# A change to a kernel

A Trainium2 kernel in raw Bass. Each change is traced through the code before it is run; then its result is given, and at the end why.

## The inputs

From the reference program:

~~~python
D_MODEL = 1024
BATCH = 1
SEQ = 512
DEPTH = 2
MEM_LEN = 256
N_BRANCH = 4
CHUNK = 64
EPS = 1e-6
MLSTM_HEADS = 4
MLSTM_HD = D_MODEL // (N_BRANCH * MLSTM_HEADS)
MLSTM_W = MLSTM_HEADS * MLSTM_HD
CONV_WIDTH = 4
GLA_HEADS = 4
GLA_DK = D_MODEL // (2 * N_BRANCH * GLA_HEADS)
GLA_DV = D_MODEL // (N_BRANCH * GLA_HEADS)
GLA_QK_W = GLA_HEADS * GLA_DK
GLA_V_W = GLA_HEADS * GLA_DV
GLA_RANK = 16
GLA_TAU = 16.0
S5_GROUP = 16
S5_GROUPS = D_MODEL // (N_BRANCH * S5_GROUP)
S5_W = S5_GROUPS * S5_GROUP
S5_STATE = 64
S5_DT_MIN = 0.001
S5_DT_MAX = 0.1
HGRN_HEADS = 4
HGRN_DK = D_MODEL // (N_BRANCH * HGRN_HEADS)
HGRN_W = HGRN_HEADS * HGRN_DK
XATTN_HEADS = 4
XATTN_HD = D_MODEL // XATTN_HEADS
MLP_HIDDEN = 4 * D_MODEL
MIX_SPLIT_WIDTHS = (
    MLSTM_W, MLSTM_W, MLSTM_W, MLSTM_HEADS, MLSTM_HEADS, MLSTM_W,
    GLA_QK_W, GLA_QK_W, GLA_V_W, GLA_RANK, GLA_V_W,
    S5_W,
    HGRN_W, HGRN_W, HGRN_W, HGRN_W,
    N_BRANCH * D_MODEL,
)
~~~

The reference program's inputs, by name, type and shape:

~~~text
x: float32 [1, 512, 1024]
mem: float32 [1, 256, 1024]
norm_mix: float32 [2, 1024]
w_in: float32 [2, 1024, 7192]
mlstm_conv_w: float32 [2, 4, 512]
mlstm_conv_b: float32 [2, 512]
mlstm_i_bias: float32 [2, 4]
mlstm_f_bias: float32 [2, 4]
mlstm_norm: float32 [2, 256]
gla_w_a2: float32 [2, 16, 128]
gla_b_a: float32 [2, 128]
gla_norm: float32 [2, 256]
s5_lam_re: float32 [2, 16, 64]
s5_lam_im: float32 [2, 16, 64]
s5_b_re: float32 [2, 16, 64, 16]
s5_b_im: float32 [2, 16, 64, 16]
s5_c_re: float32 [2, 16, 16, 64]
s5_c_im: float32 [2, 16, 16, 64]
s5_d: float32 [2, 16, 16]
s5_log_step: float32 [2, 16]
s5_w_glu: float32 [2, 256, 512]
s5_b_glu: float32 [2, 512]
hgrn_lb_logits: float32 [2, 256]
hgrn_norm: float32 [2, 256]
w_branch: float32 [2, 4, 256, 1024]
w_out: float32 [2, 1024, 1024]
norm_xattn: float32 [2, 1024]
norm_mem: float32 [2, 1024]
xattn_w_q: float32 [2, 1024, 1024]
xattn_w_kv: float32 [2, 1024, 2048]
xattn_w_o: float32 [2, 1024, 1024]
norm_mlp: float32 [2, 1024]
mlp_w1: float32 [2, 1024, 4096]
mlp_w2: float32 [2, 4096, 1024]
norm_final: float32 [1024]
~~~

## The kernel

This version passes the check below. Parts that the changes do not touch are left out, as marked.

~~~python
from contextlib import ExitStack
import numpy as np
import concourse.bass as bass
from concourse import mybir
F32 = mybir.dt.float32
F32R = mybir.dt.float32r
I32 = mybir.dt.int32
ALU = mybir.AluOpType
ACT = mybir.ActivationFunctionType
P = 128
D = 1024
KC = D // P
# ... lines 13 to 15 left out
CH = 64
NCH = SEQ // CH
TT = SEQ // P
EPS = 1e-6
HD = 64
# ... lines 21 to 26 left out
BW = 256
# ... lines 28 to 31 left out
COL = {}
# ... lines 33 to 56 left out
def shape_constants():
# ... lines 58 to 63 left out
    put("head_mean", (r[:, None] // HD == r[None, :] // HD).astype(np.float32) / HD)
# ... lines 65 to 89 left out
    put("in_pair", np.stack([(r // w) % 2 == n for w in (GDK, HD) for n in range(2)], 1).astype(np.float32))
# ... lines 91 to 99 left out
def block_order():
# ... lines 101 to 107 left out
    order += [("q0", "full"), ("val0", "wide"), ("q1", "full"), ("q2", "full"), ("q3", "full"), ("val1", "wide")]
# ... lines 109 to 116 left out
UNIT, UNITS = {}, []
for _name, _kind in BLOCKS:
    UNIT[_name] = len(UNITS)
    UNITS += [(_name, n) for n in range({"full": 4, "wide": 8, "branch": 1}[_kind])]
# ... lines 121 to 128 left out
def is_last(u):
    name, part = UNITS[u]
    return part == units_of(name) - 1
# ... lines 132 to 154 left out
def build(nc, ins, out):
    (x, mem, norm_mix, w_in, mlstm_conv_w, mlstm_conv_b, mlstm_i_bias, mlstm_f_bias, mlstm_norm, gla_w_a2, gla_b_a,
     gla_norm, s5_lam_re, s5_lam_im, s5_b_re, s5_b_im, s5_c_re, s5_c_im, s5_d, s5_log_step, s5_w_glu, s5_b_glu,
# ... lines 158 to 161 left out
    with ctx:
# ... lines 163 to 191 left out
        SM = sb("small", [P, 64])
# ... lines 193 to 203 left out
        ones64, neg_mask, reset = const("ones"), const("neg"), const("reset")
# ... lines 205 to 216 left out
        MIX = ctx.enter_context(nc.psum_tensor("mix", [P, 4 * 512], F32))
        M = [MIX[:, 512 * b:512 * b + 512] for b in range(4)]
        def bc(ap, axis, n):
# ... lines 220 to 222 left out
            return a.to_broadcast(shape)
# ... lines 224 to 247 left out
        class Mixer:
            def __init__(self, pre, tiles, dk, q, k, v, g, gr, e, xx, att, kt, state, o, sq, gscale, oscale, norm):
# ... lines 250 to 259 left out
                self.S = Rf(state, 2)[:, :tiles * 7 * HD].rearrange("p (j c v) -> p j c v", j=tiles, c=7)
# ... lines 261 to 277 left out
        hg = Mixer("hg", 2, HD, 4, 2, 6, 0, 8, 10, 14, 18, 20, 22, 10, 12, 1.0, 0.5, "hgrn_norm")
        gl = Mixer("gl", 1, GDK, 26, 27, 28, 32, 30, 10, 12, 14, 20, 22, 12, 10, 1.0 / 16.0, GDK ** -0.5, "gla_norm")
        KEYS = {1: [Rf(21, 1), Rf(23, 1)], 2: [Rf(20, 2), Rf(22, 2)]}
        CIN = YR[:, 8:8 + 5, :].rearrange("p a b -> p (a b)")[:, 0:4 * 515].rearrange("p (j t) -> p j t", j=4)
        MV = Rf(5, 2).rearrange("p (t c) -> p t c", t=TT)
# ... lines 283 to 285 left out
        def ones_and_values(rows, t, h):
            one, v = 512 * (8 + 4) + 64, 512 * (8 + 5) + t * BW + HD * h
# ... lines 288 to 291 left out
        MATT = Rf(18, 2).rearrange("p (b c) -> p b c", b=2)
# ... lines 293 to 296 left out
        MC = (HD ** -0.5) / 4.0
        MAW = Rf(32, 1)[:, 0:256].rearrange("p (t c) -> p t c", t=TT)
        MDEC = SM[:, 0:16].rearrange("p (j c) -> p j c", j=2)
# ... lines 300 to 311 left out
        ST = [Rf(12, 2), Rf(14, 2), Rf(18, 2)]
        SX = [Rf(28 + 2 * n, 2).rearrange("p (t n) -> p t n", t=8) for n in range(2)]
        UU = R(26, 2)
        T4 = [Rf(20, 2), Rf(28, 2)]
        GATE_AHEAD = {(2, 1): R(10, 2), (2, 2): R(12, 2), (0, 1): R(30, 2)}
        WGLU = Rf(8, 2).rearrange("p (k c) -> p k c", k=2)
        YS, GE = R(20, 2), R(22, 2)
        CT = YR[:, 4, :].rearrange("p (r c) -> p r c", r=2)
        PW = sb("s5_pw", [P, 2, S5_T + 1, 8])
        PS = sb("s5_small", [P, 24, 8])
        S5T = [sb("s5_tmp", [P, 32]), PS[:, 19:23, :].rearrange("p a b -> p (a b)")]
        s_names = ("prm", "sin_in", "sin_ready", "xp_zero", "xp_ready", "cp_ready", "ct_done", "ct_ready", "bt_done", "bt_ready", "kk_done", "kk_ready",
                   "cl_ready", "u_ready", "w_done", "u4_in", "x_ready", "y_done", "wglu_in", "ys_ready", "sq", "poly", "tanh",
                   "ge_ready", "glu_done", "val_ready")
        ss = {n: sem("s5_" + n) for n in s_names}
        MHhi = YS_R[:, 8:16, :]
        MHlo = YS_R[:, 16:24, :]
        MBASE = Rf(28, 4).rearrange("p (k m) -> p k m", k=KC)
        MMhi = YS_R[:, 28:32, :].rearrange("p a b -> p (a b)").rearrange("p (k m) -> p k m", k=KC)
        MMlo = YS_R[:, 32:36, :].rearrange("p a b -> p (a b)").rearrange("p (k m) -> p k m", k=KC)
        MMX = Rf(16, 4).rearrange("p (k m) -> p k m", k=KC)
        KThi = YS_R[:, 36:40, :].rearrange("p a b -> p (a b)").rearrange("p (k m) -> p k m", k=KC)
        Qhi, Qlo = MG_R, YS_R[:, 16:24, :]
        QUERIES_AT, VALUES_LOW_AT = (8, 12, 14, 16), (10, 18)
        VMhi, VMlo = (YS_R[:, 4 * n:4 * n + 4, :].rearrange("p a b -> p (a b)").rearrange("p (m c) -> p m c", m=2) for n in range(2))
        PB = [Rf(0, 2).rearrange("p (t m) -> p t m", t=TT), Rf(2, 2).rearrange("p (t m) -> p t m", t=TT)]
        PTB = [(YS_R[:, 12 + 2 * n:14 + 2 * n, :], Hlo[:, 2 * n:2 * n + 2, :]) for n in range(2)]
        OThi, OTlo = YS_R[:, 16:24, :], YS_R[:, 24:32, :]
        RC, RN = SM[:, 24:28], SM[:, 28:32]
        AST = PS[:, 0:8, :].rearrange("p a b -> p (a b)").rearrange("p (n t) -> p n t", n=4)
        a_names = ("base_free", "mem_base_in", "mmx", "mm_hi", "mm_ready", "kqv_hi", "kt_ready", "vm_ready", "q_ready", "sc_done", "mx_ready", "p_exp", "p_ready",
                   "pt_done", "pt_hi", "pt_ready", "o_done", "ohi_ready", "osplit_ready")
        at = {n: sem("attn_" + n) for n in a_names}
        def score_pair(h):
            return G[psum_set("o0")[0]] if h == 2 else M[0:2]
        def out_pair(h):
            return M[0:2] if h % 2 else G[psum_set(f"o{h // 2}")[0]]
        APT = M[2:4]
        up_a, up_v, uphi, uplo = sem("up_relu"), sem("up_squared"), sem("up_hi"), sem("up_ready")
        FB = [G[(DEPTH * NBLOCK - 2) % 2], G[(DEPTH * NBLOCK - 1) % 2], M[0:2], M[2:4]]
        UPX = [TH[:, b, :] for b in range(2)]
        NS = R(32)[:, 0, :]
        MHID = [[YS_R[:, 16 * b + 8 * p:16 * b + 8 * p + 8, :] for p in range(2)] for b in range(2)]
        YB = [[YS_R[:, 4 * b:4 * b + 2, :], YS_R[:, 4 * b + 2:4 * b + 4, :]] for b in range(2)]
        BRANCH_AT = {3: 0, 1: 1, 0: 0, 2: 1}
        BRANCH_NO = {3: 0, 1: 1, 0: 2, 2: 3}
        block = ctx.enter_context(nc.Block())
        def chained(eng, chain):
            count = {}
            def do(ins, s=None):
                s = chain if s is None else s
                count[s.name] = count.get(s.name, 0) + 1
                ins.then_inc(s, 1)
                eng.wait_ge(s, count[s.name])
            return do
        def wait_for_place(eng, u):
            layer, unit = divmod(u - RING, NUNIT)
            if is_last(unit):
                n = layer * NBLOCK + BLOCK[UNITS[unit][0]]
                eng.wait_ge(gemm_done[n % 2], 2 * (n // 2) + 2)
            else:
                eng.wait_ge(unit_used, INNER[u - RING])
        def unit_at(u):
            return WR[:, u % RING, :], WHi[:, u % RING, :], WLo[:, u % RING, :]
        @block.sync
        def _(sp):
            sp.dma_start(CO[:, 0:P], consts[:, 0:P]).then_inc(p_x[0], 16)
            for t in range(TT):
                sp.dma_start(R(2 * t, 2).rearrange("p a b -> p (a b)"), x[0, t * P:(t + 1) * P, :]).then_inc(p_x[t], 16)
                if t == 0:
                    sp.wait_ge(p_vec, 1)
# ... lines 383 to 388 stand in the diff
                                  ("s5_b_glu", s5_b_glu)):
                    n = src.shape[1] // P
                    sp.dma_start(stage[PROW[name]:PROW[name] + n, :],
                                 src[l].rearrange("(a b) -> a b", b=P)).then_inc(landed, 16)
                    yield
                sp.dma_start(stage[PROW["mlstm_conv_w"]:PROW["mlstm_conv_w"] + 16, :],
                             mlstm_conv_w[l].rearrange("k (a b) -> (k a) b", b=P)).then_inc(landed, 16)
                yield
                sp.dma_start(stage[PROW["s5_d"]:PROW["s5_d"] + 2, :],
                             s5_d[l].rearrange("(a g) h -> a (g h)", a=2)).then_inc(landed, 16)
                yield
                for name, src in (("s5_lam_re", s5_lam_re), ("s5_lam_im", s5_lam_im)):
                    sp.dma_start(stage[PROW[name]:PROW[name] + 8, :],
                                 src[l].rearrange("(t a) q -> t (a q)", a=2)).then_inc(landed, 16)
                    yield
                for m in range(2):
                    sp.dma_start(stage[PROW[f"lb{m}"]:PROW[f"lb{m}"] + 2, :],
                                 hgrn_lb_logits[m].rearrange("(a b) -> a b", b=P)).then_inc(landed, 16)
                    yield
                sp.dma_start(stage[PROW["norm_final"]:PROW["norm_final"] + 8, :],
                             norm_final.rearrange("(a b) -> a b", b=P)).then_inc(landed, 16)
                yield
                r = PROW["if_bias"]
                sp.dma_start(stage[r:r + 1, 0:4], mlstm_i_bias[l:l + 1, :]).then_inc(landed, 16)
# ... lines 413 to 423 stand in the diff
                    u = L * NUNIT + unit
                    row = part * 2 * P
                    def rows(src, c, r0=0):
                        return src[r0 + row:r0 + row + 2 * P, c:c + BW]
                    if name.startswith("branch"):
                        b, c = int(name[6]), int(name[8])
                        src = w_branch[L][b, :, c * BW:(c + 1) * BW]
                    elif name == "g_qk":
                        src = rows(w_in[L], COL["g_q"])
                    elif name in COL:
                        src = rows(w_in[L], COL[name])
                    elif name.startswith("gate"):
                        src = rows(w_in[L], COL["gates"] + int(name[4]) * D + int(name[6]) * BW)
                    elif name.startswith("val"):
                        src = xattn_w_kv[L][part * P:(part + 1) * P, D + int(name[3]) * 512:D + int(name[3]) * 512 + 512]
                    elif name.startswith("out"):
                        src = rows(w_out[L], int(name[3]) * BW)
                    elif name.startswith("kv"):
                        src = rows(xattn_w_kv[L], int(name[2]) * BW)
                    elif name.startswith("q"):
                        src = rows(xattn_w_q[L], int(name[1]) * BW)
                    elif name.startswith("o"):
                        src = rows(xattn_w_o[L], int(name[1]) * BW)
                    elif name.startswith("up"):
                        src = rows(mlp_w1[L], (4 * int(name[2]) + int(name[4])) * BW)
                    else:
                        src = rows(mlp_w2[L], int(name[6]) * BW, int(name[4]) * D)
                    if u >= RING:
                        wait_for_place(sp, u)
                    if name.startswith("val"):
                        sp.dma_start(WR[:, u % RING, :], src).then_inc(raw_in[u % RING], 16)
                    else:
                        sp.dma_start(WR[:, u % RING, :].rearrange("p (k c) -> p k c", k=2),
                                     src.rearrange("(k p) c -> p k c", p=P)).then_inc(raw_in[u % RING], 16)
                    if u == 12 or (L < DEPTH - 1 and (name, part) == ("up1_0", 0)):
                        nl = L if u == 12 else L + 1
                        for what, wide, to in (("m_i", 8, 0), ("g_a", RANK, 8)):
                            src = w_in[nl][:, COL[what]:COL[what] + wide].rearrange("(k p) c -> p k c", p=P)
                            sp.dma_start(NW[:, :, to:to + wide], src, allow_slow_non_contiguous=True).then_inc(nw_in, 16)
                    if u == 4:
                        sp.dma_start(CO[:, P:], consts[:, P:]).then_inc(p_dma, 16)
                    if u == 8:
                        sp.dma_start(R(20, 4).rearrange("p (t a) b -> p t (a b)", t=2),
                                     mem[0].rearrange("(t p) d -> p t d", p=P)).then_inc(p_rows, 16)
                        sp.dma_start(LM[:, :, :], level_masks.rearrange("p (l c) -> p l c", c=CH)).then_inc(p_rows, 16)
                        sp.wait_ge(p_pe, 1)
                        for _ in param_rows(0, p_rows):
                            pass
                        rows1 = param_rows(1, p_x[1])
                        sp.wait_ge(p_pe, 7)
                    if 9 <= u < 18:
                        for _ in range(3):
                            next(rows1, None)
                    if u == UNIT["gate3_0"]:
                        sp.wait_ge(p_act, 7)
                        sp.dma_start(mem_scratch, YR[:, 0:4, :].rearrange("p a b -> p (a b)")).then_inc(p_out, 16)
                    if unit == 10:
                        if L:
                            sp.wait_ge(ss["kk_done"], L * PER_LAYER["s5_kk_done"])
                        else:
                            sp.wait_ge(p_vec, 2)
                        for g in range(4):
                            sp.dma_start(WA2[32 * g + 8:32 * g + 8 + RANK, :], gla_w_a2[L]).then_inc(params_in, 16)
                        for r, (b, c) in enumerate(((s5_b_re, s5_c_re), (s5_b_im, s5_c_im))):
                            sp.dma_start(BRI[:, r, :, :], b[L].rearrange("(t a) q h -> (a q) t h", a=2)).then_inc(params_in, 16)
                            sp.dma_start(CRI[:, r, :, :], c[L].rearrange("(f g) h q -> (g h) f q", f=2)).then_inc(params_in, 16)
                    if (name, part) in U4_AFTER:
                        i4 = U4_AFTER.index((name, part))
                        if i4 == 0:
                            sp.wait_ge(*of_layer(ss["u_ready"], 2))
                            last_set, last_used = psum_set("branch1_3")
                            sp.wait_ge(gemm_done[last_set], 2 * last_used + 2)
                        for uu in range(S5_T):
                            j = S5_T - 1 - uu
                            src = UU[32 * i4:32 * i4 + 32, :, :].rearrange("p f (j n) -> p f j n", j=S5_T)[:, :, j, :]
                            sp.dma_start(U4[32 * uu:32 * uu + 32, i4::4, :], src).then_inc(ss["u4_in"], 16)
# ... lines 500 to 502 left out
                    if (name, part) == ("branch2_3", 0):
# ... lines 504 to 520 left out
        def _(pe):
            def mm(o, w, a, start=True, stop=True):
                return pe.matmul(o, w, a, start=start, stop=stop, skip_group_check=True)
            def parts(name, hi, lo, kind="fm", n=SEQ, ready=None, ready_at=0):
# ... lines 525 to 527 left out
                u0, units, kcs = first_unit(name), units_of(name), 1 if kind == "wide" else 2
                for un in range(units):
                    u = u0 + un
                    w_at = lambda W, k, c, m: W[:, u % RING, k * BW + c:k * BW + c + m]
                    nt = {"fm": 2, "tm": n // P, "wide": n // P}[kind]
                    first = True
                    for reg in range(nt):
                        for k in range(kcs):
# ... lines 536 to 548 left out
                            elif kind == "wide":
# ... lines 550 to 563 left out
                            for q, (a, b) in enumerate(ops):
                                i = mm(o, a, b, start=start and q == 0, stop=last and q == 2)
# ... lines 566 to 569 left out
                    yield
            def some(block, n):
                for _ in range(n):
                    next(block)
            def rest(block):
                for _ in block:
                    pass
            def gemm(*args, **kind):
                rest(parts(*args, **kind))
            def norm(n):
                pe.wait_ge(*of_layer(sq_used, 7 * n + 7))
                mm(M[3][:, :], mean_w, NS).then_inc(ms_done, 1)
            def norm_tokens(n, bank):
                pe.wait_ge(*of_layer(sq_used, 7 * n + 7))
                for t in range(TT):
                    i = mm(bank[:, t:t + 1], NS[:, t * P:(t + 1) * P], mean_w[:, 0:1])
                return i
            def pair_scores(m, l):
                if m.J == 2:
                    if l >= 3:
                        pe.wait_ge(*of_layer(m.picked, max(2, l - 2)))
                    for j in range(2):
                        for c in range(NCH):
                            o = M[(l + 1) % 4][64 * (c % 2):64 * (c % 2) + 64, (j * 4 + c // 2) * CH:(j * 4 + c // 2 + 1) * CH]
                            at_ = (j * NCH + c) * CH
                            i = mm(o, KEYS[2][l % 2][:, at_:at_ + CH], m.X[l % 2][:, at_:at_ + CH])
# ... lines 596 to 598 left out
                for c in range(NCH):
                    for p in range(2):
                        rows = slice(64 * p, 64 * p + 64)
                        o = M[pair_bank(l) + p][64 * (c % 2):64 * (c % 2) + 64, (c // 2) * P:(c // 2 + 1) * P]
                        i = mm(o.rearrange("p (h x) -> p h x", h=2)[:, :, 0:CH // 2], KEYS[1][l % 2][rows, c * CH:(c + 1) * CH],
                               m.X[l % 2][rows, c * CH:(c + 1) * CH])
                i.then_inc(m.lev_done, 1)
            def scores(m, l):
# ... lines 607 to 619 left out
                for h in range(4):
                    rows = slice(m.dk * (h % m.per), m.dk * (h % m.per) + m.dk)
                    base = (h // m.per) * SEQ
                    for c in range(NCH):
                        at_ = m.score_cols(h) + (c // 2) * CH
# ... lines 625 to 628 left out
                        i = mm(m.score_bank(l, h)[64 * (c % 2):64 * (c % 2) + 64, at_:at_ + n], kk[rows, tok], late)
# ... lines 630 to 637 left out
            def state_in(m):
# ... lines 639 to 641 left out
                for h in range(4):
                    r0 = m.dk * (h % m.per)
                    for c in range(NCH):
                        p0 = 64 * (c % 2)
                        at_ = (h // m.per) * 256 + (c // 2) * HD
                        i = mm(M[2 + c % 2][r0:r0 + m.dk, at_:at_ + HD], m.KT[p0:p0 + 64, c // 2, m.dk * h:m.dk * h + m.dk],
                               m.V[p0:p0 + 64, c // 2, HD * h:HD * h + HD])
                i.then_inc(m.kv_done, 1)
            def outputs(m):
                pe.wait_ge(*of_layer(m.s_ready, 2))
                for j in range(2):
                    for t in range(TT):
                        for a in range(2):
                            part = slice(64 * a, 64 * a + 64)
                            for h in (2 * j, 2 * j + 1):
                                rows = slice(64 * (h % 2), 64 * (h % 2) + 64)
                                at_ = m.place(h, t)
                                i = mm(M[2 * a + j][rows, t * CH:(t + 1) * CH], m.V[part, t, HD * h:HD * h + HD], m.att[part, at_:at_ + CH], start=t == 0, stop=False)
                    i.then_inc(m.within, 1)
                for j in range(2):
                    pe.wait_ge(*of_layer(m.within, j + 1))
                    for c in range(1, NCH):
                        for h in (2 * j, 2 * j + 1):
                            rows = slice(64 * (h % 2), 64 * (h % 2) + 64)
                            jt, r0 = h // m.per, m.dk * (h % m.per)
                            at_ = (c // 2) * CH
                            i = mm(M[2 * (c % 2) + j][rows, at_:at_ + CH], m.S[r0:r0 + m.dk, jt, c - 1, :],
                                   m.Q[r0:r0 + m.dk, jt * SEQ + c * CH:jt * SEQ + (c + 1) * CH], start=False, stop=True)
                    i.then_inc(m.o_done, 1)
            def head_norm(n, sq):
                for j in range(2):
                    pe.wait_ge(*(of_layer(ms["mh_ready"], j + 1) if n == 2 else of_layer(head_sq, 2 * n + j + 1)))
                    for hp in range(2):
                        rows, of = slice(64 * hp, 64 * hp + 64), slice(64 * (hp ^ j), 64 * (hp ^ j) + 64)
                        i = mm(M[2 + j][of, :], head_mean[rows, rows], sq[rows, j, :])
# ... lines 677 to 713 left out
                else:
                    for k in range(6):
                        x_columns(t, (k,), XB).then_inc(p_pe, 1)
            for L in range(DEPTH):
                now[0] = L
                block = parts("r_i", *U, kind="tm", ready=u_ready)
                some(block, 2 if L else 1)
                if L == 0:
                    for k, (s, count) in ((6, (u_hi, 1)), (7, (p_vec, 3))):
                        pe.wait_ge(s, count)
                        for t in range(TT):
                            i = x_columns(t, (k,), XB)
                        i.then_inc(p_pe, 1)
                    rest(block)
                    pe.wait_ge(p_dma, 16)
                if L == 0:
                    block = parts("g_v", *U, kind="tm")
                    some(block, 1)
                norm_tokens(0, M[2])
                norm(0)
                rest(block)
                if L:
                    gemm("g_v", *U, kind="tm")
                if L == 0:
                    params(0)
                gemm("r_f", *H, ready=h_ready)
                if L == 0:
                    params(1)
                gemm("r_q", *H)
                if L == 0:
                    mem_columns()
                gemm("g_qk", *H)
                if L == 0:
                    pe.wait_ge(p_act, 7)
                pe.wait_ge(*of_layer(narrow_v, 1))
                for k in range(KC):
                    g = k % 4
                    i = mm(M[3][32 * g:32 * g + 32, :], NWS[:, k, :], X[:, k, :], start=k < 4, stop=k >= 4)
                i.then_inc(narrow_pe, 1)
                scores(hg, 0)
                block = parts("g_r", *H)
                some(block, 1)
                pe.wait_ge(*of_layer(narrow_v, 2))
                mm(M[3][0:36, :], const("if_sel"), NT).then_inc(narrow_pe, 1)
                pe.wait_ge(*of_layer(params_in, 16 * 8))
                mm(M[2][:, :], WA2[:, :], NT).then_inc(narrow_pe, 1)
                rest(block)
                pe.wait_ge(*of_layer(gl.gate_in, 2))
                scores(hg, 1)
                block = parts("r_g", *H)
                some(block, 2)
                scores(hg, 2)
                rest(block)
                scores(hg, 3)
                block = gate_parts(3, 0)
                some(block, 2)
                scores(hg, 4)
                rest(block)
                scores(hg, 5)
                block = parts("m_q", *H)
                some(block, 2)
                scores(hg, 6)
                some(block, 1)
                decayed_keys(hg)
                rest(block)
                state_in(hg)
                block = parts("m_k", *H)
                some(block, 2)
                outputs(hg)
                some(block, 1)
                head_norm(0, hg.SQ)
                rest(block)
# ... lines 786 to 796 stand in the diff
                scores(gl, 3)
                block = gate_parts(3, 1)
                some(block, 3)
                scores(gl, 4)
                rest(block)
                branch_gemm(3, 1)
                block = gate_parts(3, 2)
                some(block, 1)
                scores(gl, 5)
                rest(block)
                scores(gl, 6)
                branch_gemm(3, 2)
                block = gate_parts(3, 3)
                decayed_keys(gl)
                some(block, 1)
                state_in(gl)
                rest(block)
                branch_gemm(3, 3)
                outputs(gl)
                block = parts("s_u", *H)
                some(block, 1)
                head_norm(1, gl.SQ)
                rest(block)
                gate_gemm(1, 0)
                pe.wait_ge(*of_layer(ms["stack_ready"], 3))
                for t in range(TT):
                    i = pe.transpose(M[0][:, t * 64:(t + 1) * 64], R(23)[0:64, 0, t * P:(t + 1) * P], ident[0:64, 0:64])
                i.then_inc(ms["aw_done"], 1)
                pe.wait_ge(*of_layer(head_rs, 8))
                pe.wait_ge(*of_layer(ms["rows_split"], 2))
                for j in range(2):
                    mm(M[1 + j][:, :], pair_sel[:, 0, j, :], AROWS).then_inc(ms["ib_done"], 1)
                    if j:
                        pe.wait_ge(*of_layer(ms["rows_out"], 1))
                    mm(M[3 if j == 0 else 0][:, :], pair_sel[:, 1, j, :], AROWS).then_inc(ms["aw_done"], 1)
                branch_gemm(1, 0)
                gate_gemm(1, 1)
                pe.wait_ge(*of_layer(ms["ib_ready"], 4))
                pe.wait_ge(*of_layer(ms["rows_out"], 3))
                pe.wait_ge(*of_layer(ms["rows_split"], 4))
                for hp in range(2):
                    for j in range(2):
                        i = mm(M[hp][:, j * 256:j * 256 + 256], head_sel[:, 2 * j + hp, :, :], BROWS)
                    i.then_inc(ms["mex_mqk_done"], 1)
                for h in range(4):
                    rows = slice(64 * (h % 2), 64 * (h % 2) + 64)
                    for c in range(NCH):
                        tok = slice(c * CH, c * CH + CH)
                        at_ = (h // 2) * 256 + (c // 2) * CH
                        i = mm(M[2 + h % 2][64 * (c % 2):64 * (c % 2) + 64, at_:at_ + CH], MQK[2 + h // 2][rows, tok], MQK[h // 2][rows, tok])
                i.then_inc(ms["mex_mqk_done"], 1)
                branch_gemm(1, 1)
                pe.wait_ge(*of_layer(ms["mex_v"], 2))
                for j in range(2):
                    for t in range(TT):
                        i = pe.transpose(M[j][:, t * P:(t + 1) * P], MQK[2 + j][:, t * P:(t + 1) * P], ident)
                    i.then_inc(ms["mkt_done"], 1)
                gate_gemm(1, 2)
                pe.wait_ge(*of_layer(ms["mkt_ready"], 2))
                pe.wait_ge(*of_layer(ms["matt_ready"], 2))
                pe.wait_ge(*of_layer(values_ready, VALUES_AT["mlstm"]))
                for h in range(4):
                    rows = slice(64 * (h % 2), 64 * (h % 2) + 64)
                    for c in range(NCH):
                        p0 = 64 * (c % 2)
                        bank = M[2 * (c % 2) + h // 2]
                        at_ = (c // 2) * 128
                        w = MKT[p0:p0 + 64, c // 2, h // 2, h % 2, :]
                        i = mm(bank[rows, at_:at_ + 128].rearrange("p (a s) -> p a s", a=2), w, ones_and_values(slice(p0, p0 + 64), c // 2, h))
                i.then_inc(ms["mkv_done"], 1)
                branch_gemm(1, 2)
                gate_gemm(1, 3)
                pe.wait_ge(*of_layer(ms["matt_ready"], 2))
                pe.wait_ge(*of_layer(ms["ms_ready"], 2))
                def memory_out(part):
                    n = 1 - part
# ... lines 873 to 886 stand in the diff
                        for c in range(1, NCH):
                            for hp in range(2):
                                rows = slice(64 * hp, 64 * hp + 64)
                                i = mm(M[2 * (c % 2) + j][rows, (c // 2) * CH:(c // 2 + 1) * CH], MS[j][rows, c - 1, 64 - 64 * part:128 - 64 * part],
                                       MQT[rows, j, c * CH:(c + 1) * CH], start=False, stop=True)
                        i.then_inc(ms["mo_done"], 1)
                memory_out(1)
                branch_gemm(1, 3)
                memory_out(0)
                gate_gemm(0, 0)
                head_norm(2, MSQ)
                gate_gemm(0, 1)
                branch_gemm(0, 0)
                pe.wait_ge(*of_layer(ss["cp_ready"], 2))
                for r in range(2):
                    for f in range(2):
                        i = pe.transpose(M[0][:, (2 * r + f) * P:(2 * r + f + 1) * P], R(24 + r)[:, 0, f * P:(f + 1) * P], ident)
                i.then_inc(ss["ct_done"], 1)
                pe.wait_ge(*of_layer(head_rs, 12))
                for n in range(4):
                    r, t0 = n // 2, 4 * (n % 2)
                    pe.wait_ge(*of_layer(ss["xp_ready"], r + 1))
                    if n == 3:
                        branch_gemm(0, 1)
                        pe.wait_ge(*of_layer(ss["bt_ready"], 1))
                    for t in range(4):
                        i = pe.transpose(M[1 + n % 3][:, t * P:(t + 1) * P], flat(XP[:, r, :, t0 + t, :]), ident)
                    i.then_inc(ss["bt_done"], 1)
                pe.wait_ge(*of_layer(ss["ct_ready"], 1))
                kk = M[0][:, 0:256].rearrange("p (t c) -> p t c", t=8)
                for f in range(2):
                    for t in range(4 * f, 4 * f + 4):
                        for u in range(S5_T):
                            for r in range(2):
                                i = mm(kk[32 * u:32 * u + 32, t, :], XP[:, r, u, t, :], CT[:, r, 32 * t:32 * t + 32],
                                       start=r == 0, stop=r == 1)
                i.then_inc(ss["kk_done"], 1)
                block = gate_parts(0, 2)
                some(block, 2)
                pe.wait_ge(*of_layer(ss["u_ready"], 2))
                pe.wait_ge(*of_layer(ss["bt_ready"], 4))
                pe.wait_ge(*of_layer(ss["kk_ready"], 6))
                pe.wait_ge(*of_layer(ss["u4_in"], 16 * 16))
                for t in range(8):
                    for r in range(2):
                        at_ = (2 * (t // 4) + r) * S5_N
                        for a in range(2):
                            half = slice(64 * a, 64 * a + 64)
                            i = mm(M[t % 4][half, at_:at_ + S5_N], BT[:, t, r, half], U4[:, t, :])
                i.then_inc(ss["w_done"], 1)
                rest(block)
                branch_gemm(0, 2)
                gate_gemm(0, 3)
                branch_gemm(0, 3)
                gate_gemm(2, 0)
                gate_gemm(2, 1)
                pe.wait_ge(*of_layer(ss["cl_ready"], 1))
                pe.wait_ge(*of_layer(ss["x_ready"], 1))
                for f in range(2):
                    for j in range(S5_T):
                        for what in range(3):
                            for i4 in range(4):
                                t, r = 4 * f + i4, what - 1
                                rows = slice(32 * i4, 32 * i4 + 32)
                                if what == 0:
                                    mm(M[f][rows, j * S5_N:(j + 1) * S5_N], KST[:, j, t, :], U4[:, t, :], start=j == 0, stop=False)
                                else:
                                    i = mm(M[f][rows, j * S5_N + 1:(j + 1) * S5_N], CL[:, r, j, t, :], SX[r][:, t, 0:S5_N - 1],
                                           start=False, stop=r == 1)
                    i.then_inc(ss["y_done"], 1)
                block = gate_parts(2, 2)
                some(block, 2)
                pe.wait_ge(*of_layer(ss["wglu_in"], 16))
                pe.wait_ge(*of_layer(ss["ge_ready"], 2))
                for n in range(4):
                    for k in range(2):
                        i = mm(M[n][:, :], WGLU[:, k, n * P:(n + 1) * P], GE[:, k, :], start=k == 0, stop=k == 1)
                    i.then_inc(ss["glu_done"], 1)
                rest(block)
# ... lines 966 to 974 left out
                def attn_scores(h):
# ... lines 976 to 978 left out
                    for t in range(TT):
                        for k in (2 * h, 2 * h + 1):
                            for n, (q, kt) in enumerate(((Qhi, KThi), (Qhi, KTlo), (Qlo, KThi))):
                                i = mm(score_pair(h)[t // 2][:, (t % 2) * 256:(t % 2) * 256 + 256], q[:, k, t * P:(t + 1) * P],
                                       kt[:, k, :], start=k % 2 == 0 and n == 0, stop=k % 2 == 1 and n == 2)
                    i.then_inc(at["sc_done"], 1)
                for c in range(4):
                    gemm(f"q{c}", *H, ready=h_ready if c == 0 else None, ready_at=8)
                    if c == 0:
                        gemm("val0", *mmin, kind="wide", n=MEM)
# ... lines 989 to 1000 left out
                def attn_out(h, k):
# ... lines 1002 to 1009 left out
                    for n, (v, p) in enumerate(((VMhi, phi), (VMlo, phi), (VMhi, plo))):
                        for m in range(2):
                            i = mm(out_pair(h)[k][:, :], v[:, m, cols], p[:, m, :], start=n == 0 and m == 0, stop=n == 2 and m == 1)
# ... lines 1013 to 1016 left out
                block = parts("val1", *mmin, kind="wide", n=MEM)
                some(block, 4)
# ... lines 1019 to 1022 left out
                rest(block)
# ... lines 1024 to 1071 left out
            for t in range(TT):
                mm(M[3][:, 384 + t:385 + t], NS[:, t * P:(t + 1) * P], mean_w[:, 0:1], stop=False)
                i = mm(M[3][:, 384 + t:385 + t], TH[:, 1, t * P:(t + 1) * P], mean_w[:, 0:1], start=False)
# ... lines 1075 to 1078 left out
        def _(act):
            do = chained(act, a_chain)
            eps, one = SM[:, 63:64], SM[:, 62:63]
# ... lines 1082 to 1109 left out
            def factor(t, src):
                do(act.activation(t, src, ACT.Ln, bias=eps), rstd_ready)
                do(act.activation(t, t, ACT.Exp, scale=-0.5), rstd_ready)
            def factors(n):
                act.preload_act_table_set(LOG_SET)
                act.wait_ge(*of_layer(ms_done, n + 1))
                if n == 1:
                    factor(SM[:, 16:20], M[3][:, 0:TT])
                else:
                    factor(NS, M[3][:, :])
                if n == 0:
                    factor(SM[:, 32:36], M[2][:, 0:TT])
# ... lines 1122 to 1126 left out
            def values_out(name, dst):
                for b, bank, free in banks(name):
                    for t in (2 * b, 2 * b + 1):
                        do(act.activation(dst[:, t, :], bank[:, (t % 2) * 256:(t % 2) * 256 + 256], ACT.Copy, scale=SM[:, 32 + t:33 + t]),
                           values_ready)
                    act.nop().then_inc(free, 1)
            def banks(name):
# ... lines 1134 to 1136 left out
                for b in range(2):
                    act.wait_ge(gemm_done[s], 2 * used + b + 1)
                    yield b, G[s][b], gemm_free[s]
# ... lines 1140 to 1179 left out
            def head_rstd(n, sq):
                act.preload_act_table_set(LOG_SET)
                for j in range(2):
                    act.wait_ge(*of_layer(head_ms, 2 * n + j + 1))
                    floor = SM[:, 60:61] if n == 2 else eps
# ... lines 1185 to 1218 left out
            for L in range(DEPTH):
# ... lines 1220 to 1226 left out
                if L == 0:
                    act.wait_ge(p_rows, 16 * 23)
                    for t in range(2):
                        do(act.activation(flat(R(16, 2)), flat(R(20 + 2 * t, 2)), ACT.Square, accum_out=SM[:, 40 + t:41 + t]))
                    do(act.activation(SM[:, 42:44], SM[:, 40:42], ACT.Ln, scale=1.0 / D, bias=eps))
                    do(act.activation(SM[:, 44:46], SM[:, 42:44], ACT.Exp, scale=-0.5), p_act)
# ... lines 1233 to 1293 left out
                do(act.activation(PS[:, 3, :], PS[:, 3, :], ACT.Sin, scale=-1.0, bias=SM[:, 61:62]), ss["sin_ready"])
# ... lines 1295 to 1304 left out
                for b, bank, free in banks("m_v"):
                    do(act.activation(MV[:, 2 * b:2 * b + 2, :], bank[:, :].rearrange("p (t c) -> p t c", t=2), ACT.Copy), values_ready)
# ... lines 1307 to 1329 left out
                do(act.activation(R(21)[r32, 0, :], R(21)[r32, 0, :], ACT.Ln, bias=SM[r32, 62:63]), ms["a1"])
# ... lines 1331 to 1363 left out
                do(act.activation(flat(MATT), flat(MATT), ACT.Exp), ms["mex_ready"])
# ... lines 1365 to 1394 left out
                for i4 in range(4):
                    for r in range(2):
                        src = M[i4][:, :].rearrange("p (f r n) -> p f r n", f=2, r=2)[:, :, r, :]
                        do(act.activation(SW[r][:, i4::4, :], src, ACT.Copy), ss["ct_ready"] if (i4, r) == (3, 1) else None)
# ... lines 1399 to 1408 left out
                for j in range(2):
                    act.wait_ge(*of_layer(ss["glu_done"], 3 + j))
                    do(act.activation(R(24 + j)[:, 0, :], M[2 + j][:, :], ACT.Tanh, scale=0.25, bias=SM[:, 48 + j:49 + j]))
# ... lines 1412 to 1502 left out
            fdo(act.activation(SM[:, 32:36], M[3][:, 384:384 + TT], ACT.Ln, bias=eps))
            fdo(act.activation(SM[:, 32:36], SM[:, 32:36], ACT.Exp, scale=-0.5))
            for t in range(TT):
                if t == TT - 1:
                    act.wait_ge(p_pe, PRO_PE + 3)
                fdo(act.activation(R(2 * t)[:, 0, :], FB[t][0][:, :], ACT.Copy, scale=SM[:, 32 + t:33 + t]))
        @block.vector
        def _(dve):
# ... lines 1511 to 1564 left out
            def level_diff(m, l):
# ... lines 1566 to 1571 left out
                mid = g[:, :, 0, w - 1:w].to_broadcast([P, n, w])
                tt(e[:, :, 0, :], mid, g[:, :, 0, :], ALU.subtract, m.d_ready)
                tt(e[:, :, 1, :], g[:, :, 1, :], mid, ALU.subtract, m.d_ready)
            def level_mul(m, l):
# ... lines 1576 to 1581 left out
                keys = KEYS[m.J][l % 2]
                if l <= (1, 2)[m.J - 1]:
                    tt(keys, m.E[l % 2], m.K, ALU.mult)
                else:
                    tt(v(keys)[:, :, 0, :], e[:, :, 0, :], k[:, :, 0, :], ALU.mult)
# ... lines 1587 to 1591 left out
            def pick(m, l):
# ... lines 1593 to 1606 left out
                if m.J == 2:
                    src = M[(l + 1) % 4].rearrange("p (n c) -> p n c", n=16)
                else:
                    b = pair_bank(l)
                    src = MIX[:, 512 * b:512 * b + 1024].rearrange("p (n c) -> p n c", n=16)[:, :, 0:CH // 2]
                mask = LM[:, l, :].rearrange("p (s a c) -> p s a c", a=2, c=w)[:, :, 1, :]
                do(dve.copy_predicated(dst, bc(mask, 1, 16), src.rearrange("p n (s c) -> p n s c", c=w)), m.picked)
            def last_decay(m):
                g = m.Gc.rearrange("p (c t) -> p c t", t=CH)
                e0 = m.E[0].rearrange("p (c t) -> p c t", t=CH)
                tt(e0, ends(m).to_broadcast([P, m.W // CH, CH]), g, ALU.subtract, m.d_ready)
# ... lines 1618 to 1623 left out
            def states(m):
                dve.wait_ge(*of_layer(m.kv_done, 1))
                eg = m.E[1].rearrange("p (c t) -> p c t", t=CH)
                for c in range(7):
                    for jt in range(m.J):
                        kv = M[2 + c % 2][:, jt * 256 + (c // 2) * HD:jt * 256 + (c // 2) * HD + HD]
# ... lines 1630 to 1653 left out
            do(dve.memset(SM[:, 61:62], PI / 2))
            do(dve.memset(SM[:, 60:61], TINY))
            do(dve.memset(SM[:, 62:63], 1.0))
            do(dve.memset(SM[:, 63:64], EPS))
# ... lines 1658 to 1671 left out
            for L in range(DEPTH):
# ... lines 1673 to 1675 left out
                if L == 0:
                    dve.wait_ge(p_pe, 10)
                    do(dve.tensor_copy(PTA[:, 0, KC:], M[0][:, KC:NROW]))
                    do(dve.tensor_copy(PTA[:, 0, PROW["step"]:PROW["step"] + 8], SM[:, 16:24]))
                    dve.wait_ge(p_act, 5)
                    for t in range(2):
                        do(dve.tensor_scalar(flat(R(20 + 2 * t, 2)), flat(R(20 + 2 * t, 2)), SM[:, 44 + t:45 + t], None, ALU.mult),
# ... lines 1683 to 1691 left out
                    do(dve.tensor_copy(PTA[:, 1, PROW["step"]:PROW["step"] + 8], SM[:, 24:32]), p_vec)
# ... lines 1693 to 1696 left out
                for j in range(2):
                    js = slice(j * SEQ, (j + 1) * SEQ)
                    do(dve.tensor_tensor(SM[:, 50 + j:51 + j], col("hg_c1", j), col("hg_c0", j), ALU.subtract))
                    ts(X1[:, js], X0[:, js], SM[:, 50 + j:51 + j], None, ALU.add, s=hg.g_ready)
# ... lines 1701 to 1778 left out
                def powers(w):
                    t1, t2 = S5T[0][:, 0:8 * w].rearrange("p (a b) -> p a b", b=8), S5T[1][:, 0:8 * w].rearrange("p (a b) -> p a b", b=8)
                    cmul(Ur[:, w + 1:2 * w + 1, :], Ui[:, w + 1:2 * w + 1, :], Ur[:, 1:w + 1, :], Ui[:, 1:w + 1, :],
                         Ur[:, w:w + 1, :].to_broadcast([P, w, 8]), Ui[:, w:w + 1, :].to_broadcast([P, w, 8]), t1, t2)
# ... lines 1783 to 1858 left out
                do(dve.memset(SM[0:4, 52:53], 0.0))
                do(dve.tensor_copy(SM[0:4, 53:60], ck(mt)[:, 0:7, CH - 1]))
                tt(ck(it), ck(bmr), SM[0:4, 52:60].unsqueeze(2).to_broadcast([4, NCH, CH]), ALU.add)
                tt(ck(wx), ck(st), ck(bmr)[:, :, CH - 1:CH].to_broadcast([4, NCH, CH]), ALU.add, ms["v1"])
# ... lines 1863 to 1867 left out
                c8 = lambda ap: ap.unsqueeze(2).to_broadcast([P, 8, 16])
# ... lines 1869 to 1887 left out
                for hp in range(2):
                    for j in range(2):
                        o = MATT[:, hp, j * 256:(j + 1) * 256].rearrange("p (t c) -> p t c", t=TT)
                        a = MAW[:, :, 2 * j + hp:2 * j + hp + 1].to_broadcast([P, TT, CH])
                        tt(o, a, bc(neg_mask, 1, TT), ALU.add)
                for hp in range(2):
                    dve.wait_ge(*of_layer(ms["mex_mqk_done"], hp + 1))
                    tt(MATT[:, hp, :], M[hp][:, :], MATT[:, hp, :], ALU.add, ms["mex_v"])
                dve.wait_ge(*of_layer(ms["mex_ready"], 1))
                dve.wait_ge(*of_layer(ms["mex_mqk_done"], 3))
                for hp in range(2):
                    tt(MATT[:, hp, :], MATT[:, hp, :], M[2 + hp][:, :], ALU.mult, ms["matt_ready"])
                merge(1, 1)
                for j in range(2):
                    dve.wait_ge(*of_layer(ms["mkt_done"], j + 1))
                    w = MAW[:, :, 32 + 2 * j:34 + 2 * j].unsqueeze(3).to_broadcast([P, TT, 2, HD])
# ... lines 1904 to 1906 left out
                def phases(w):
                    t1, t2 = (Rf(24 + n, 1)[:, 0:8 * w].rearrange("p (t n) -> p t n", t=8) for n in range(2))
                    cmul(TB[0][:, :, w:2 * w], TB[1][:, :, w:2 * w], TB[0][:, :, 0:w], TB[1][:, :, 0:w],
                         TB[0][:, :, w - 1:w].to_broadcast([P, 8, w]), TB[1][:, :, w - 1:w].to_broadcast([P, 8, w]), t1, t2)
# ... lines 1911 to 1940 left out
                pw = lambda n: PW[:, n, 0:S5_T, :].unsqueeze(3).to_broadcast([P, S5_T, 8, 16])
                bx = lambda ap: ap.unsqueeze(1).to_broadcast([P, S5_T, 8, 16])
                def inputs(r, at_):
                    dve.wait_ge(*of_layer(ss["xp_zero"], r + 1))
                    one_, two = (Rf(at_ + 2 * n, 1).rearrange("p (u t h) -> p u t h", u=S5_T, t=8) for n in range(2))
# ... lines 1946 to 1966 left out
                pj = lambda n: PW[:, n, 1:S5_T + 1, :].unsqueeze(3).to_broadcast([P, S5_T, 8, 32])
                cx = lambda n: CT[:, n, :].rearrange("p (t c) -> p t c", t=8).unsqueeze(1).to_broadcast([P, S5_T, 8, 32])
# ... lines 1969 to 1975 left out
                do(dve.tensor_copy(rr, PS[:, 8 + S5_T, :].unsqueeze(2).to_broadcast([P, 8, S5_N])))
# ... lines 1977 to 2000 left out
                do(dve.tensor_scalar(SM[:, 48:50], PTA[:, now[0], PROW["s5_b_glu"] + 2:PROW["s5_b_glu"] + 4], 0.5, None, ALU.mult))
# ... lines 2002 to 2054 left out
                def maxima(h):
# ... lines 2056 to 2059 left out
                    if h == 0:
                        dve.wait_ge(*of_layer(rstd_ready, 6))
                        ts(RC, SM[:, 16:20], 1.0 / 16.0, None, ALU.mult)
                        ts(RN, SM[:, 16:20], -1.0 / 16.0, None, ALU.mult)
# ... lines 2064 to 2159 left out
            for t in range(TT):
                dve.wait_ge(p_pe, PRO_PE + (3 if t == TT - 1 else 1))
                dve.tensor_scalar(R(2 * t + 1)[:, 0, :], FB[t][1][:, :], SM[:, 32 + t:33 + t], None, ALU.mult).then_inc(p_vec, 1)
_INS = ['x', 'mem', 'norm_mix', 'w_in', 'mlstm_conv_w', 'mlstm_conv_b', 'mlstm_i_bias', 'mlstm_f_bias', 'mlstm_norm',
        'gla_w_a2', 'gla_b_a', 'gla_norm', 's5_lam_re', 's5_lam_im', 's5_b_re', 's5_b_im', 's5_c_re', 's5_c_im', 's5_d',
        's5_log_step', 's5_w_glu', 's5_b_glu', 'hgrn_lb_logits', 'hgrn_norm', 'w_branch', 'w_out', 'norm_xattn',
# ... lines 2166 to 2182 left out
~~~

## The check

Each version is built for the chip and then run in the instruction-level simulator with its race detector on. The run must end, and the outputs must be finite and agree with the reference within bounds. A version can fail by a data race, a semaphore race, a deadlock, NaN or inf, wrong values, a read of memory that it has not written, or a refusal by the build. The simulator fills memory that was never written with NaN and refuses most reads of bytes that still belong to an earlier tile. The race detector takes semaphore waits and drains, with what follows from them, as order. Queue order serves between TensorE's matmuls and transposes, except in the row-tile case below; on another engine it does not order a compute instruction's write after an earlier compute instruction's read, whatever the distance. It also counts as data races, when nothing orders them, two engines on one PSUM bank and 32-partition quadrant, reads included; two matmuls from different row tiles of one tiling mode into one bank and quadrant; and two Pool instructions in which different Q7 cores both read or both write the same 16 partitions, the cores being counted from each operand's start partition. A wait on an engine's compute instruction covers its earlier compute instructions. Most reads of SBUF or PSUM bytes last written under another tensor's name are refused, padding included.

## Change 1, to the kernel above

~~~diff
--- before.py
+++ after.py
@@ -383,6 +383,11 @@
                     sp.dma_start(Rf(24, 1)[0:KC, 0:P], norm_mix[0].rearrange("(a b) -> a b", b=P)).then_inc(p_x[0], 16)
             def param_rows(l, landed):
                 stage = Rf(24 + l, 1)[:, 0:P]
+                for a in range(2):
+                    src = s5_log_step[l].rearrange("(t a) -> a t", a=2)[a:a + 1, :]
+                    sp.dma_start(SM[64 * a:64 * a + 64, 16 + 8 * l:24 + 8 * l],
+                                 src.to_broadcast([64, 8]), allow_slow_non_contiguous=True).then_inc(landed, 16)
+                    yield
                 for name, src in (("norm_mix", norm_mix), ("norm_xattn", norm_xattn), ("norm_mem", norm_mem),
                                   ("norm_mlp", norm_mlp), ("mlstm_conv_b", mlstm_conv_b), ("mlstm_norm", mlstm_norm),
                                   ("gla_norm", gla_norm), ("hgrn_norm", hgrn_norm), ("gla_b_a", gla_b_a),
@@ -413,11 +418,6 @@
                 yield
                 sp.dma_start(stage[r:r + 1, 32:36], mlstm_f_bias[l:l + 1, :]).then_inc(landed, 16)
                 yield
-                for a in range(2):
-                    src = s5_log_step[l].rearrange("(t a) -> a t", a=2)[a:a + 1, :]
-                    sp.dma_start(SM[64 * a:64 * a + 64, 16 + 8 * l:24 + 8 * l],
-                                 src.to_broadcast([64, 8]), allow_slow_non_contiguous=True).then_inc(landed, 16)
-                    yield
             for L in range(DEPTH):
                 now[0] = L
                 for unit, (name, part) in enumerate(UNITS):
@@ -786,11 +786,10 @@
                 block = parts("m_v", *H, kind="tm")
                 some(block, 1)
                 scores(gl, 0)
-                some(block, 2)
+                rest(block)
                 scores(gl, 1)
-                rest(block)
                 block = parts("m_o", *H)
-                some(block, 2)
+                some(block, 3)
                 scores(gl, 2)
                 rest(block)
                 branch_gemm(3, 0)
@@ -873,14 +872,14 @@
                     for j in range(2):
                         if part == 0:
                             pe.wait_ge(*of_layer(ms["rows_out"], 4 + j))
-                        for t in range(TT):
+                        for t in range(TT if part == 0 else 1):
                             for a in range(2):
                                 keys = slice(64 * a, 64 * a + 64)
                                 for hp in range(2):
                                     rows, h = slice(64 * hp, 64 * hp + 64), 2 * j + hp
-                                    w = MV[keys, t, HD * h:HD * h + HD] if part == 0 else ones64[keys]
+                                    w, n = (MV[keys, t, HD * h:HD * h + HD], CH) if part == 0 else (ones64[keys], TT * CH)
                                     at_ = j * 256 + t * CH
-                                    i = mm(M[2 * a + j][rows, t * CH:(t + 1) * CH], w, MATT[keys, hp, at_:at_ + CH], start=t == 0, stop=False)
+                                    i = mm(M[2 * a + j][rows, t * CH:t * CH + n], w, MATT[keys, hp, at_:at_ + n], start=t == 0, stop=False)
                         i.then_inc(ms["within"], 1)
                     for j in range(2):
                         pe.wait_ge(*of_layer(ms["within"], 2 * n + j + 1))
~~~

### Trace

1. Hunks in order.
 - `param_rows`: the two `s5_log_step` DMAs into `SM[64a:64a+64, 16+8l:24+8l]` move from the tail to the head of the generator, incrementing `landed`.
 - The tail copy of those DMAs and their `yield` is removed.
 - PE stream: `m_v` now runs to its end before `scores(gl, 1)`, and `m_o` runs three units before `scores(gl, 2)`. This touches G banks, ring places and M banks.
 - `memory_out`: for `part == 1` four 64-column ones matmuls become one of `TT * CH` = 256 columns. The operands are `ones64`, `MATT` and banks `M[2a+j]`, the semaphore is `ms["within"]`, and the local name `n` gains a new binding.

2. Does the DMA move change a count? The generator still issues the same DMAs, each with 16, so the totals on `p_rows` and `p_x[1]` stand. For l=0 all are issued at `u == 8` in one go, after `sp.wait_ge(p_pe, 1)`, and ACT waits for `p_rows, 16 * 23`, the full total. A partial count would say nothing about which DMA landed, and that printed wait does not use one. The PE wait ahead of the transposes is left out.

3. For l=1, units 9 to 17 give 27 calls of `next`, and `next(rows1, None)` tolerates exhaustion. Columns 24:32 of `SM` are now written at u=9 instead of near the end. Is another user live there? `RC` and `RN` are written in `maxima`, in attention, far later. `SM[:, 40:46]` and the constants at 60 to 63 are disjoint. The reader, `do(dve.tensor_copy(PTA[:, 1, ...], SM[:, 24:32]), p_vec)`, has its wait in omitted lines. No printed line conflicts.

4. Does the PE reorder close a cycle? `m_v` has kind `full`, so 4 units. The old order was 1, score 0, 2, score 1, 1. The new one is 1, score 0, 3, score 1. For `m_o` it was 2, score 2, 2, and is now 3, score 2, 1. Order among weight units is unchanged, so `wait_for_place` sees the same sequence from `unit_used` and `gemm_done`. Projection results go to G and level scores to M, so no bank is newly shared. `MV = Rf(5, 2)` lies at 5 and 6, clear of the `gl` slots 10 to 32, so an earlier evacuation of `m_v` does not overwrite level operands. Whether an engine splits the fourth unit only after a pick of level 1 is in omitted lines; this stays unsettled.

5. Are the wide ones matmuls right as arithmetic? With part=1, `range(TT if part == 0 else 1)` gives t=0 only. For j=0, a=0, hp=0: output `M[0][0:64, 0:256]`, moving `MATT[0:64, 0, 0:256]`. For j=1, a=1, hp=1: `M[3][64:128, 0:256]` from `MATT[64:128, 1, 256:512]`. The stationary operand was the same `ones64[keys]` for each t, so the four column blocks come out equal to before. 256 fp32 columns fit a bank. `start=True` clears bits in the bank over the written quadrants (the Trainium skill, "PSUM — Partial Sum Buffer"); hp=0 and hp=1 use different quadrants, and the write sets the bits for all 256 columns, so the later `start=False` state matmuls add. Row tiles a=0 and a=1 use banks `j` and `2+j`, so they never share one.

6. What does the new unpacking do to names? `def memory_out(part):` opens with `n = 1 - part`. Inside the loop stands `w, n = (MV[...], CH) if part == 0 else (ones64[keys], TT * CH)`. Both are locals of one Python function; a `for` body has no scope of its own. After the first loop, `n` is no longer `1 - part`.

7. Follow `memory_out(1)`, the first call. `n` starts at 0 and the first loop leaves it at 4 * 64 = 256. The loop increments `ms["within"]` twice, once per j. Next comes `pe.wait_ge(*of_layer(ms["within"], 2 * n + j + 1))`. The intended target at j=0 is 1; it is now 2*256+0+1 = 513. In layer 0 the only printed increments are these two, with two more in `memory_out(0)`, which stands later on the same PE queue behind this wait. The semaphore is at 2 and cannot reach 513.

8. Would `memory_out(0)` be any better? There `n` ends at 64, giving a target of 129 against an intended 3, with a layer total of 4. It is never reached anyway. PE stops, `mo_done` is not raised, and every engine needing later PE work stalls.

9. Weighing: the rebound `n` fires on every schedule in layer 0, before any output is formed. The unseen splitting order of step 4 is merely possible. The matmul widening and the DMA move hold in the printed lines. The forecast is a hang at the first `within` wait of `memory_out(1)`.

Verdict before the run: it deadlocks (chance of passing: 2 in 100).

### Result

The version deadlocked.

~~~text
DeadlockException: Deadlock detected!
simulate(): machine quiescent with 56 timeline(s) still parked — deadlock:
  core 0 I-15953: parked on SemWait { wait: SyncWait { sync_type: semaphore, id: 202, ant_name: Some("mlstm_mo_done"), wait_mode: sem_ge_imm, wait_value: Some(1), wait_reg: None }, receive_overhead_ns: 8 }
  core 0 I-1808: parked on SemWait { wait: SyncWait { sync_type: semaphore, id: 121, ant_name: Some("split_hi"), wait_mode: sem_ge_imm, wait_value: Some(93), wait_reg: None }, receive_overhead_ns: 35 }
[cut]
~~~

## Trying a fix

Step 7 of the trace found this fault: the unpacking rebinds `n` to 256, so PE stops at the first `within` wait in `memory_out(1)` and `mlstm_mo_done` never reaches the 1 that I-15953 is parked on. The wait on `split_hi` for 93 likely follows from it. A separate name for the width cures it.

~~~diff
--- before.py
+++ after.py
@@ -878,7 +878,7 @@
                                 for hp in range(2):
                                     rows, h = slice(64 * hp, 64 * hp + 64), 2 * j + hp
-                                    w, n = (MV[keys, t, HD * h:HD * h + HD], CH) if part == 0 else (ones64[keys], TT * CH)
+                                    w, wide = (MV[keys, t, HD * h:HD * h + HD], CH) if part == 0 else (ones64[keys], TT * CH)
                                     at_ = j * 256 + t * CH
-                                    i = mm(M[2 * a + j][rows, t * CH:t * CH + n], w, MATT[keys, hp, at_:at_ + n], start=t == 0, stop=False)
+                                    i = mm(M[2 * a + j][rows, t * CH:t * CH + wide], w, MATT[keys, hp, at_:at_ + wide], start=t == 0, stop=False)
                         i.then_inc(ms["within"], 1)
                     for j in range(2):
~~~

With `n` left at `1 - part`, the waits ask for 1 and 2 in `memory_out(1)` and for 3 and 4 in `memory_out(0)`, which the four increments per layer supply. The name `wide` is read nowhere else in the function. The remaining risk is a second fault hidden so far: the reordered `m_v` and `m_o` units against left-out waits, or the earlier `s5_log_step` DMAs. The printed lines show neither, so a pass is likely. Chance of passing: 85 in 100.

The patched version passed the check.

The run confirms that the hang is gone and that the two `within` waits of each `memory_out` call are met in the simulator; the patched version was not run on a chip. The patch cures the fault and gives up nothing: the wide ones matmul, the unit reorder and the moved DMAs all stay. No run tested those hunks alone. That `split_hi` merely followed was a guess at left-out lines, marked likely; the pass agrees with it.

## Why change 1 failed

The deciding rule is Python scoping in the kernel's code: a `for` body has no scope of its own, so a name bound in it outlives the loop. Before the change no line of that loop bound `n`, so the wait targets kept `1 - part`. A chip would hang too (not run), since the built program holds a wait that its increments cannot reach; the Trainium skill's "Debugging Trainium Hangs" lists unsatisfiable semaphore waits as a cause.

The trace in hindsight. The forecast of a deadlock was right. Steps 6 and 7 decided it, and both hold; the numbers of step 8 recount as well. Step 4 left open, on left-out lines, whether an engine splits the fourth unit only after a later pick; the patched version keeps that reorder, so in the simulator it closes no cycle. Steps 2 and 3 also rested partly on unprinted waits; the same pass covers the moved `s5_log_step` DMAs and the widened matmuls of step 5 there, and says nothing about a chip.

To carry over. When an edit inside a kernel-building function binds a name, in a loop or outside one, search the rest of that function for the same name, above all in semaphore targets computed after the binding, and recompute those targets with the last value bound.
